# A change to a kernel

A Trainium2 kernel in Tile for eight cores. Each change is traced through the code before it is run; then its result is given, and at the end why.

## The inputs

From the reference program:

~~~python
D_MODEL = 2048
BATCH = 1
SEQ = 256
DEPTH = 2
GRID_W = 64
N_MIXERS = 2
HEAD_DIM = 128
A_HEADS = 16
A_KV_HEADS = 4
ROPE_THETA = 10000.0
A_Q_BLOCK = 128
A_QKV_WIDTH = (A_HEADS + 2 * A_KV_HEADS) * HEAD_DIM
B_GROUPS = ((128, 1), (512, 4), (2048, 16))
B_HEADS_PER_GROUP = 8
B_Q_BLOCK = 64
B_WIDTH = len(B_GROUPS) * B_HEADS_PER_GROUP * HEAD_DIM
B_QKV_WIDTH = 3 * B_WIDTH
REL_BUCKETS = 32
REL_MAX_DISTANCE = 1024
D_FF = 5632
CONV_WIDTH = 3
EPS = 1e-6
NEG_INF = -1e30
N_A_LAYERS = (DEPTH + 1) // 2
N_B_LAYERS = DEPTH // 2
kernel_name = "hybrid_axial_gqa_dilated_convffn_encoder"
_drawn_inputs = setup_float32
def setup_float32(seed: int = 0) -> dict:
    key = jax.random.key(0)
    ks = jax.random.split(key, 16)
    f32 = jnp.float32
    nrm = lambda k, shape, sc: jax.random.normal(k, shape, f32) * sc
    return {
        "x": jax.random.normal(ks[0], (BATCH, SEQ, D_MODEL), f32),
        "a_w_qkv": nrm(ks[1], (N_A_LAYERS, D_MODEL, A_QKV_WIDTH), D_MODEL ** -0.5),
        "a_w_o": nrm(ks[2], (N_A_LAYERS, A_HEADS * HEAD_DIM, D_MODEL), (A_HEADS * HEAD_DIM) ** -0.5),
        "a_q_gain": 1.0 + nrm(ks[3], (N_A_LAYERS, HEAD_DIM), 0.02),
        "a_k_gain": 1.0 + nrm(ks[4], (N_A_LAYERS, HEAD_DIM), 0.02),
        "b_w_qkv": nrm(ks[5], (N_B_LAYERS, D_MODEL, B_QKV_WIDTH), D_MODEL ** -0.5),
        "b_w_o": nrm(ks[6], (N_B_LAYERS, B_WIDTH, D_MODEL), B_WIDTH ** -0.5),
        "rel_bias": nrm(ks[7], (REL_BUCKETS, len(B_GROUPS) * B_HEADS_PER_GROUP), 0.5),
        "mix_norm": 1.0 + nrm(ks[8], (DEPTH, D_MODEL), 0.02),
        "ffn_norm": 1.0 + nrm(ks[9], (DEPTH, D_MODEL), 0.02),
        "w_up": nrm(ks[10], (DEPTH, D_MODEL, 2 * D_FF), D_MODEL ** -0.5),
        "conv_w": nrm(ks[11], (DEPTH, CONV_WIDTH, 2 * D_FF), CONV_WIDTH ** -0.5),
        "conv_b": nrm(ks[12], (DEPTH, 2 * D_FF), 0.01),
        "w_down": nrm(ks[13], (DEPTH, D_FF, D_MODEL), D_FF ** -0.5),
        "final_norm": 1.0 + nrm(ks[14], (D_MODEL,), 0.02),
    }
def setup_float32(seed=0):
    import zlib
    import numpy as np
    out = dict(_drawn_inputs(seed))
    spreads = {}
    factors = {'a_q_gain': 8.0,
     'a_k_gain': 8.0,
     'mix_norm': 8.0,
     'conv_b': 5.507,
     'final_norm': 21.625,
     'ffn_norm': 4.929,
     'rel_bias': 3.565}
    for name, (base, spread) in spreads.items():
        noise = np.random.default_rng([zlib.crc32(name.encode()), seed]).standard_normal(out[name].shape)
        drawn = base * np.exp(spread * noise) if base else spread * noise
        out[name] = __import__('jax').numpy.asarray(drawn.astype(out[name].dtype))
    for name, factor in factors.items():
        out[name] = (out[name] * factor).astype(out[name].dtype)
    return out
def setup_inputs():
    return {k: jnp.asarray(v).astype(jnp.bfloat16) for k, v in setup_float32(0).items()}
~~~

## The kernel

This version passes the check below.

~~~python
import math
import ml_dtypes
import numpy as np
import concourse.bass as bass
from concourse import mybir
BF = mybir.dt.bfloat16
F32 = mybir.dt.float32
F16 = mybir.dt.float16
I32 = mybir.dt.int32
ALU = mybir.AluOpType
ACTF = mybir.ActivationFunctionType
AX = mybir.AxisListType
G8 = [list(range(8))]
ALL = ("core_a", "core_b", "hbm")
EPS = 1e-6
SCALE = 128 ** -0.5
NEG = -1e30
FF = 704
def input_shard_spec():
    return {
        "a_w_o": (None, None, ALL),
        "b_w_o": (None, None, ALL),
        "w_down": (None, ALL, None),
        "ffn_norm": (None, ALL),
        "final_norm": (ALL,),
    }
def _bf(a):
    return np.ascontiguousarray(np.asarray(a, np.float32).astype(ml_dtypes.bfloat16))
def _bucket(rel):
    nb, max_exact = 16, 8
    base = np.where(rel > 0, nb, 0)
    n = np.abs(rel)
    nf = np.maximum(n, 1).astype(np.float32)
    large = max_exact + (
        np.log(nf / np.float32(max_exact)) / np.float32(math.log(1024 / max_exact)) * np.float32(nb - max_exact)
    ).astype(np.int32)
    large = np.minimum(large, nb - 1)
    return base + np.where(n < max_exact, n, large)
def _rope_tables():
    pos = np.arange(256)
    inv = (10000.0 ** (-np.arange(32, dtype=np.float64) / 32)).astype(np.float32)
    rows = (pos // 64).astype(np.float32)[:, None] * inv[None]
    cols = (pos % 64).astype(np.float32)[:, None] * inv[None]
    t = [np.cos(rows), np.cos(cols), np.sin(rows), np.sin(cols), -np.sin(rows), -np.sin(cols)]
    return np.stack(t, axis=1).astype(np.float32)
def kernel(tc, ins, outs):
    nc = tc.nc
    out = outs[0]
    ident_np = np.eye(128)
    c_ident = nc.inline_tensor(_bf(np.stack([ident_np, ident_np[::-1]], axis=1)), name="c_ident")
    c_rope = nc.inline_tensor(np.ascontiguousarray(_rope_tables().reshape(2, 128, 6, 32).transpose(1, 0, 2, 3)), name="c_rope")
    delta = np.arange(511) - 255
    oh = np.zeros((32, 512), np.float32)
    oh[_bucket(delta), np.arange(511)] = 1.0
    c_oh = nc.inline_tensor(_bf(oh), name="c_oh")
    mk = np.full((24, 512), NEG, np.float32)
    for g, dil in enumerate((1, 4, 16)):
        ok = (np.abs(delta) <= 64 * dil) & (delta % dil == 0)
        mk[g * 8:(g + 1) * 8, :511][:, ok] = 0.0
    c_mask = nc.inline_tensor(mk, name="c_mask")
    with tc.sbuf_pool(name="const", bufs=1) as cp, tc.sbuf_pool(name="wts", bufs=1) as wp, \
            tc.sbuf_pool(name="big", bufs=1) as bp, tc.sbuf_pool(name="work", bufs=2) as kp, \
            tc.psum_pool(name="ps", bufs=7) as pp, tc.psum_pool(name="pw", bufs=1) as pw, \
            tc.tile_pool(name="dr", bufs=1, space=bass.MemoryType.DRAM) as dp:
        def bank(shape=(128, 512), dt=F32, name="bk"):
            return pp.tile(list(shape), dt, name=name, tag="bk")
        chain = []
        def after(inst, on, why):
            tc.add_manual_dep(inst.ins, on.ins.name, mybir.DependencyInfo(mybir.DependencyClass.Sync, mybir.DependencyReason.DATA), reason=why)
        def load(out_, in_, depth=3):
            d = nc.sync.dma_start(out=out_, in_=in_)
            if len(chain) >= depth:
                after(d, chain[-depth], "pace")
            chain.append(d)
            return d
        gates = {}
        def opens(name, inst):
            for d in gates.pop(name, []):
                after(d, inst, name)
        ordered = tc.manual_schedule(engines={mybir.EngineType.PE, mybir.EngineType.DVE, mybir.EngineType.Activation, mybir.EngineType.SP})
        ordered.__enter__()
        x_sb = [bp.tile([128, 2048], BF, name=f"x_sb{t}", tag=("A", "A2")[t]) for t in range(2)]
        ident = cp.tile([128, 2, 128], BF, name="ident")
        idb = ident[:, 0, :]
        flip = ident[:, 1, :]
        grow0 = cp.tile([16, 128], BF, name="grow0")
        grow = cp.tile([8, 128], BF, name="grow")
        rope = bp.tile([128, 2, 6, 32], F32, name="rope", tag="oy0")
        gqk = cp.tile([128, 2, 128], BF, name="gqk")
        nc.sync.dma_start(out=x_sb[0][:], in_=ins["x"][0, 0:128, :])
        pid = nc.sync.partition_id()
        nc.scalar.dma_start(out=ident[:], in_=c_ident[:, :, :])
        nc.scalar.dma_start(out=grow0[:], in_=ins["mix_norm"][0, :].rearrange("(k p) -> k p", p=128))
        identf = cp.tile([128, 128], F32, name="identf")
        wqa = wp.tile([128, 16, 512], BF, name="wqa", tag="wqa")
        aq = ins["a_w_qkv"]
        kv = pid // 2
        chunks = ((0, 4), (4, 8), (8, 12), (12, 14), (14, 16))
        for c, (k0, k1) in enumerate(chunks):
            rows = slice(k0 * 128, k1 * 128)
            ks = slice(k0, k1)
            nc.sync.dma_start(out=wqa[:, ks, 0:256], in_=aq[0, rows, bass.ds(pid * 256, 256)].rearrange("(k p) c -> p k c", p=128))
            nc.sync.dma_start(out=wqa[:, ks, 256:384], in_=aq[0, rows, bass.ds(kv * 128 + 2048, 128)].rearrange("(k p) c -> p k c", p=128))
            nc.sync.dma_start(out=wqa[:, ks, 384:512], in_=aq[0, rows, bass.ds(kv * 128 + 2560, 128)].rearrange("(k p) c -> p k c", p=128))
            if c == 0:
                nc.sync.dma_start(out=x_sb[1][:], in_=ins["x"][0, 128:256, :])
            if c == 2:
                nc.sync.dma_start(out=gqk[:, 0, :], in_=ins["a_q_gain"][0, :].partition_broadcast(128))
                nc.sync.dma_start(out=gqk[:, 1, :], in_=ins["a_k_gain"][0, :].partition_broadcast(128))
                nc.sync.dma_start(out=rope[:], in_=c_rope[:, :, :, :])
        def small(out_, in_):
            nc.sync.dma_start(out=out_, in_=in_)
        xres = cp.tile([128, 2, 256], BF, name="xres")
        small(xres[:], ins["x"][0, :, bass.ds(pid * 256, 256)].rearrange("(t p) c -> p t c", p=128))
        small(grow[0:4, :], ins["ffn_norm"][:, :].rearrange("l (k p) -> (l k) p", p=128))
        small(grow[4:6, :], ins["mix_norm"][1, bass.ds(pid * 256, 256)].rearrange("(k p) -> k p", p=128))
        gfin = cp.tile([128, 256], BF, name="gfin")
        onesw = bp.tile([128, 512], BF, name="onesw", tag="warm")
        nc.vector.memset(onesw[:], 1.0)
        onesf = cp.tile([128, 128], F32, name="onesf")
        nc.vector.memset(onesf[:], 1.0)
        oneb = cp.tile([128, 1], BF, name="oneb")
        nc.vector.memset(oneb[:], 1.0)
        nhalf = cp.tile([128, 4], F32, name="nhalf")
        nc.vector.memset(nhalf[:], -0.5)
        dummy = cp.tile([128, 1], F32, name="dummy")
        def warm(n, cols=512):
            a = onesw[:, 0:128]
            wbank = pw.tile([128, 512], F32, name="wbank", tag="pw")
            for _ in range(n):
                nc.tensor.matmul(wbank[:, 0:cols], a, onesw[:, 0:cols], start=True, stop=True)
        def preload(func):
            nc.scalar.activation(dummy[:], nhalf[:, 0:1], func)
        idh = cp.tile([128, 128], F16, name="idh")
        nc.vector.tensor_copy(idh[:], idb)
        nc.gpsimd.tensor_copy(identf[:], idb)
        ssx = cp.tile([128, 2], F32, name="ssx")
        junk = bp.tile([128, 2048], BF, name="junk", tag="hx0")
        xT = [bp.tile([128, 16, 128], BF, name=f"xT{t}", tag=("B", "B2")[t]) for t in range(2)]
        wqs = wqa[:].bitcast(F16)
        gTa = cp.tile([128, 16], F32, name="gTa")
        pq = [bank(), bank()]
        def x_in(t):
            nc.scalar.activation(junk[:], x_sb[t][:], ACTF.Square, accum_out=ssx[:, t:t + 1])
            for gk in range(2):
                pt = bank([128, 8, 128], BF)
                for k in range(8):
                    kb = gk * 8 + k
                    nc.tensor.transpose(pt[:, k, :], x_sb[t][:, kb * 128:(kb + 1) * 128], idb)
                nc.vector.tensor_copy(xT[t][:, gk * 8:(gk + 1) * 8, :], pt[:])
        def qkv_mm(c, t):
            for kb in range(*chunks[c]):
                nc.tensor.matmul(pq[t][:], xT[t][:, kb, :], wqs[:, kb, :], start=kb == 0, stop=kb == 15)
        def fold(c):
            for kb in range(*chunks[c]):
                nc.vector.tensor_scalar(wqs[:, kb, :], wqa[:, kb, :], gTa[:, kb:kb + 1], None, ALU.mult)
        preload(ACTF.Exp)
        warm(8)
        x_in(0)
        pg = bank([128, 16], BF)
        nc.tensor.transpose(pg[:], grow0[:], idb[0:16, 0:16])
        nc.vector.tensor_copy(gTa[:], pg[:])
        fold(0)
        warm(5)
        qkv_mm(0, 0)
        x_in(1)
        qkv_mm(0, 1)
        tab = [bp.tile([128, 2, 3, 128], F32, name=f"tab{t}", tag=("act", "qkT")[t]) for t in range(2)]
        def tables(t):
            for hh, gi in ((0, 0), (2, 1)):
                g4 = gqk[:, gi, :].rearrange("p (a b c) -> p a b c", a=2, b=2)
                cv_ = tab[t][:, 0, hh, :].rearrange("p (a b c) -> p a b c", a=2, b=2)
                sv_ = tab[t][:, 1, hh, :].rearrange("p (a b c) -> p a b c", a=2, b=2)
                nc.gpsimd.tensor_tensor(cv_, rope[:, t, 0:2, :].unsqueeze(2).to_broadcast([128, 2, 2, 32]), g4, ALU.mult)
                nc.gpsimd.tensor_tensor(sv_, rope[:, t, 2:6, :].rearrange("p (b a) c -> p a b c", b=2), g4, ALU.mult)
            nc.scalar.copy(tab[t][:, :, 1, :], tab[t][:, :, 0, :])
        rstd = cp.tile([128, 2], F32, name="rstd")
        fold(1)
        for t in range(2):
            qkv_mm(1, t)
        epsv = cp.tile([128, 2], F32, name="epsv")
        nc.vector.tensor_scalar(rstd[:], ssx[:], 1.0 / 2048, EPS, ALU.mult, ALU.add)
        nc.vector.tensor_scalar(epsv[:], rstd[:], EPS, None, ALU.mult)
        nc.gpsimd.tensor_tensor(rstd[:], rstd[:], nhalf[:, 0:2], ALU.pow)
        fold(2)
        qkv_mm(2, 0)
        fold(3)
        qkv_mm(3, 0)
        qkv_mm(2, 1)
        fold(4)
        for t in range(2):
            tables(t)
        qkv_mm(4, 0)
        qkv_mm(3, 1)
        qkv_mm(4, 1)
        stok = cp.tile([128, 2], F32, name="stok")
        sinv = cp.tile([128, 2], F32, name="sinv")
        sbc = cp.tile([128, 256], F32, name="sbc")
        nc.vector.tensor_scalar(stok[:].bitcast(I32), rstd[:].bitcast(I32), 0x7F800000, None, ALU.bitwise_and)
        nc.vector.reciprocal(sinv[:], stok[:])
        dg0 = [kp.tile([128, 128], F32, name="dg") for _ in range(2)]
        for t in range(2):
            nc.vector.tensor_scalar(dg0[t][:], identf[:], stok[:, t:t + 1], None, ALU.mult)
        woa = [bp.tile([128, 8, 256], BF, name=f"woa{i}", tag=("A", "A2")[i]) for i in range(2)]
        crow = cp.tile([88, 128], BF, name="crow")
        cw = ins["conv_w"].rearrange("l t n -> (l t) n")
        cb = ins["conv_b"]
        aux = bp.tile([32, 2048], BF, name="aux", tag="B")
        oh_sb = aux[:, 0:512]
        ln = aux[0:24, 512:1024]
        mask_sb = aux[0:24, 1024:2048].bitcast(F32)
        rb = cp.tile([32, 24], BF, name="rb")
        smalls = []
        for gv in range(2):
            for lt in range(6):
                smalls.append((crow[gv * 30 + lt * 5:gv * 30 + lt * 5 + 5, :], cw[lt, bass.ds(pid * FF + gv * 5632, 640)].rearrange("(c p) -> c p", p=128)))
            smalls.append((crow[60:66, gv * 64:(gv + 1) * 64], cw[:, bass.ds(pid * FF + gv * 5632 + 640, 64)]))
            for l in range(2):
                smalls.append((crow[66 + gv * 10 + l * 5:71 + gv * 10 + l * 5, :], cb[l, bass.ds(pid * FF + gv * 5632, 640)].rearrange("(c p) -> c p", p=128)))
            smalls.append((crow[86:88, gv * 64:(gv + 1) * 64], cb[:, bass.ds(pid * FF + gv * 5632 + 640, 64)]))
        smalls += [(oh_sb, c_oh[:, :]), (mask_sb, c_mask[:, :]), (rb[:], ins["rel_bias"][:, :]), (gfin[:], ins["final_norm"][:].partition_broadcast(128))]
        def some_small(n):
            for _ in range(min(n, len(smalls))):
                small(*smalls.pop(0))
        def load_up(l):
            w = wp.tile([128, 16, 2 * FF], BF, name=f"wup{l}", tag="wup")
            w5 = wp.tile([128, 16, 128], BF, name=f"w5{l}", tag="w5")
            for r in range(8):
                for gv in range(2):
                    d = load(w[:, r * 2:(r + 1) * 2, gv * FF:(gv + 1) * FF],
                         ins["w_up"][l, r * 256:(r + 1) * 256, bass.ds(pid * FF + gv * 5632, FF)].rearrange("(k p) c -> p k c", p=128))
                    n = 2 * r + gv
                    if n >= (8, 8)[l]:
                        gates.setdefault(f"up{l}", []).append(d)
                    elif n >= 4:
                        gates.setdefault(("o0", "y0")[l], []).append(d)
                    some_small(2)
            return w, w5
        def load_down(l):
            w = wp.tile([128, 6, 2048], BF, name=f"wdn{l}", tag="wdn")
            for c in range(5):
                for h in range(2):
                    load(w[:, c, h * 1024:(h + 1) * 1024], ins["w_down"][l, c * 128:(c + 1) * 128, h * 1024:(h + 1) * 1024])
            load(w[0:64, 5, :], ins["w_down"][l, 640:704, :])
            return w
        for i in range(2):
            for h in range(2):
                load(woa[i][:, h * 4:h * 4 + 4], ins["a_w_o"][0, i * 1024 + h * 512:i * 1024 + h * 512 + 512].rearrange("(k p) c -> p k c", p=128))
                some_small(2)
        wup0 = load_up(0)
        some_small(99)
        qT = bp.tile([128, 3, 256], F32, name="qTa", tag="qTa")
        va = cp.tile([128, 2, 128], F16, name="va")
        cs = cp.tile([128, 2, 3], F32, name="cs")
        scq = cp.tile([128, 2, 2], F32, name="scq")
        nscq = cp.tile([128, 2, 2], F32, name="nscq")
        rq = [kp.tile([128, 3, 128], F32, name="t1", tag="wa") for _ in range(2)]
        rt = [kp.tile([128, 3, 128], F32, name="t2", tag="wb") for _ in range(2)]
        ptq = [bank([128, 2, 128], F32) for _ in range(2)]
        ptk = bank([128, 2, 128], F32)
        def head_ssq(t, heads):
            for hh in heads:
                nc.scalar.activation(junk[:, hh * 128:(hh + 1) * 128], pq[t][:, hh * 128:(hh + 1) * 128], ACTF.Square, accum_out=cs[:, t, hh:hh + 1])
        def rope_mul(t, h0, h1):
            n = h1 - h0
            qk = pq[t][:, h0 * 128:h1 * 128]
            nc.vector.tensor_tensor(rq[t][:, h0:h1], qk.rearrange("p (h d) -> p h d", h=n), tab[t][:, 0, h0:h1], ALU.mult)
            t2v = rt[t][:, h0:h1].rearrange("p h (a b c) -> p (h a) b c", a=2, b=2)
            qv = qk.rearrange("p (x b c) -> p x b c", x=2 * n, b=2)
            sgv = tab[t][:, 1, h0:h1].rearrange("p h (a b c) -> p (h a) b c", a=2, b=2)
            for b in range(2):
                nc.vector.tensor_tensor(t2v[:, :, b, :], qv[:, :, 1 - b, :], sgv[:, :, 1 - b, :], ALU.mult)
        def rope_add(t, h0, h1):
            nc.vector.tensor_tensor(rq[t][:, h0:h1], rq[t][:, h0:h1], rt[t][:, h0:h1], ALU.add)
        def head_rstd(h0, h1):
            c = cs[:, :, h0:h1]
            nc.vector.scalar_tensor_tensor(c, c, 1.0 / 128, epsv[:].unsqueeze(2).to_broadcast([128, 2, h1 - h0]), ALU.mult, ALU.add)
            nc.gpsimd.tensor_tensor(c, c, nhalf[:].rearrange("p (t h) -> p t h", t=2)[:, :, 0:h1 - h0], ALU.pow)
        def k_out(t):
            kk = kp.tile([128, 128], F32, name="kk", tag="dg")
            nc.vector.tensor_scalar(kk[:], rq[t][:, 2, :], cs[:, t, 2:3], None, ALU.mult)
            nc.tensor.transpose(ptk[:, t, :], kk[:], identf[:])
        def q_out(t):
            for hh in range(2):
                nc.tensor.transpose(ptq[t][:, hh, :], rq[t][:, hh, :], identf[:])
        def q_copy(t):
            cp_ = nc.scalar.copy if t == 0 else nc.vector.tensor_copy
            cp_(qT[:, 0:2, t * 128:(t + 1) * 128], ptq[t][:, 0:2])
        hres = cp.tile([128, 2, 256], F32, name="hres")
        gT = cp.tile([128, 8], F32, name="gT")
        prx = bank([128, 520], BF)
        prv = prx[:, 0:512].rearrange("p (j t f) -> p j t f", j=2, t=2)
        for t in range(2):
            for j in range(2):
                nc.tensor.transpose(prv[:, j, t, :], xres[:, t, j * 128:(j + 1) * 128], idb)
        nc.tensor.transpose(prx[:, 512:518], grow[0:6, :], idb[0:6, 0:6])
        pb0 = bank([128, 256], F32)
        for t in range(2):
            nc.tensor.matmul(pb0[:, t * 128:(t + 1) * 128], onesf[:], dg0[t][:], start=True, stop=True)
        def v_copy(t):
            nc.scalar.activation(va[:, t, :], pq[t][:, 384:512], ACTF.Copy, scale=rstd[:, t:t + 1])
        head_ssq(0, (2,))
        rope_mul(0, 0, 3)
        head_ssq(1, (2,))
        head_rstd(2, 3)
        rope_add(0, 0, 3)
        head_ssq(0, (0, 1))
        v_copy(0)
        warm(2)
        q_out(0)
        q_copy(0)
        rope_mul(1, 2, 3)
        rope_add(1, 2, 3)
        head_ssq(1, (0, 1))
        warm(1)
        k_out(0)
        k_out(1)
        nc.scalar.copy(qT[:, 2, :], ptk[:].rearrange("p t q -> p (t q)"))
        head_rstd(0, 2)
        nc.scalar.copy(sbc[:], pb0[:])
        nc.scalar.copy(hres[:], prx[:, 0:512].rearrange("p (j n) -> p j n", j=2))
        nc.scalar.copy(gT[:, 0:6], prx[:, 512:518])
        rope_mul(1, 0, 2)
        v_copy(1)
        rope_add(1, 0, 2)
        nc.vector.tensor_scalar(scq[:], cs[:, :, 0:2], SCALE, None, ALU.mult)
        nc.vector.tensor_scalar(nscq[:], scq[:], -1.0, None, ALU.mult)
        def allgather(dst, src, stream):
            with tc.collective(replica_groups=G8, shared_outs=[dst], sems=1, stream=stream) as cc:
                (recv,) = cc.sems
                inc = cc.remote_dma_broadcast_einops(dst, src, remote_sem=recv, repeat="R p f -> S p R f")
                cc.wait_inc(recv, inc, acquire=[dst])
        def alltoall(dst, src, stream):
            with tc.collective(replica_groups=G8, shared_outs=[dst], sems=1, stream=stream) as cc:
                (recv,) = cc.sems
                inc = cc.remote_dma_broadcast_einops(dst, src, remote_sem=recv, rearrange="R p (S f) -> S p R f")
                cc.wait_inc(recv, inc, acquire=[dst])
        psc = [None, None]
        pA = [kp.tile([128, 2, 256], F16, name="pA", tag="wa") for _ in range(2)]
        mxA = cp.tile([128, 2, 2], F32, name="mxA")
        lsA = cp.tile([128, 2, 2], F32, name="lsA")
        pTA = [kp.tile([128, 2, 2, 128], F16, name="pT", tag="wb") for _ in range(2)]
        def a_max(t, hh):
            m = mxA[:, t, hh:hh + 1]
            nc.vector.tensor_reduce(m, psc[t][hh][:], AX.X, ALU.max)
            nc.vector.tensor_tensor(m, m, nscq[:, t, hh:hh + 1], ALU.mult)
            nc.scalar.activation(pA[t][:, hh, :], psc[t][hh][:], ACTF.Exp, bias=m, scale=scq[:, t, hh:hh + 1], accum_out=lsA[:, t, hh:hh + 1])
        def a_norm(t, hh):
            nc.vector.reciprocal(lsA[:, t, hh:hh + 1], lsA[:, t, hh:hh + 1])
            nc.vector.tensor_scalar(pA[t][:, hh, :], pA[t][:, hh, :], lsA[:, t, hh:hh + 1], None, ALU.mult)
        oall = [None, None]
        def a_tail(t):
            a_tail1(t)
            a_tail2(t)
        def a_tail1(t):
            pt = [bank([128, 2, 128], F16) for _ in range(2)]
            for kb in range(2):
                for hh in range(2):
                    nc.tensor.transpose(pt[kb][:, hh, :], pA[t][:, hh, kb * 128:(kb + 1) * 128], idh[:])
            nc.vector.tensor_copy(pTA[t][:, 0], pt[0][:])
            nc.scalar.copy(pTA[t][:, 1], pt[1][:])
        def a_tail2(t):
            po = bank([128, 256], F32)
            for kb in range(2):
                nc.tensor.matmul(po[:], va[:, kb, :], pTA[t][:, kb].rearrange("p h q -> p (h q)"), start=kb == 0, stop=kb == 1)
            osend = kp.tile([128, 256], F16, name="osend", tag="wc")
            opens(f"o{t}", nc.vector.tensor_copy(osend[:], po[:]))
            orecv = bp.tile([128, 8, 256], F16, name=f"oall{t}", tag=f"oy{t}")
            allgather(orecv[:], osend[:], f"s{t}")
            oall[t] = orecv
        def a_scores(t):
            psc[t] = [bank([128, 256], F32) for _ in range(2)]
            for hh in range(2):
                nc.tensor.matmul(psc[t][hh][:], qT[:, hh, t * 128:(t + 1) * 128], qT[:, 2, :], start=True, stop=True)
        a_scores(0)
        q_out(1)
        warm(3)
        a_max(0, 0)
        a_max(0, 1)
        q_copy(1)
        a_scores(1)
        a_norm(0, 0)
        a_norm(0, 1)
        a_tail1(0)
        a_max(1, 0)
        a_tail2(0)
        a_max(1, 1)
        a_norm(1, 0)
        a_norm(1, 1)
        warm(10)
        hx = []
        def wo_a(t, between=None):
            wo_stage(lambda kb: woa[kb // 8][:, kb % 8], oall[t], 2, t, lambda r, m: 2 * r + m, 0, f"s{t + 2}", hx, "up0", between)
        def wo_mm(w, xall, nper, t, kb_of, between=None):
            pha = bank([128, 512], F32)
            ph = [pha[:, 0:128], pw.tile([128, 128], F32, name="phb", tag="pw")[:]]
            for j in range(2):
                nc.tensor.matmul(ph[j], identf[:], hres[:, j, t * 128:(t + 1) * 128], start=True, stop=False)
            for j in range(2):
                n = 0
                for r in range(8):
                    for m in range(nper):
                        nc.tensor.matmul(ph[j], w(kb_of(r, m))[:, j * 128:(j + 1) * 128], xall[:, r, m * 128:(m + 1) * 128],
                                         start=False, stop=n == 8 * nper - 1)
                        n += 1
                if j == 0 and between is not None:
                    between()
            return ph, pha[:, 256:257]
        def wo_stage(w, xall, nper, t, kb_of, gain_col, stream, hd, gate, between=None):
            ph, pss = wo_mm(w, xall, nper, t, kb_of, between)
            steps = wo_rest(ph, pss, t, gain_col, stream, hd, gate)
            next(steps)
            if t == 0:
                next(steps)
            else:
                trail.append(steps)
        trail = []
        def send_hx1():
            next(trail.pop())
        def wo_rest(ph, pss, t, gain_col, stream, hd, gate):
            msg = kp.tile([128, 258], F16, name="msg", tag="msgj0")
            sq = kp.tile([128, 2, 128], BF, name="sq", tag="sqj0")
            ts = slice(t * 128, (t + 1) * 128)
            for j in range(2):
                nc.scalar.activation(sq[:, j, :], ph[j], ACTF.Square)
                nc.vector.scalar_tensor_tensor(msg[:, j * 128:(j + 1) * 128], ph[j], gT[:, gain_col + j:gain_col + j + 1], sbc[:, ts], ALU.mult, ALU.mult)
                nc.vector.tensor_copy(hres[:, j, ts], ph[j])
            yield
            for j in range(2):
                mm = nc.tensor.matmul(pss, sq[:, j, :], oneb[:], start=j == 0, stop=j == 1)
            nc.scalar.copy(msg[:, 256:258].bitcast(F32), pss)
            recv = bp.tile([128, 8, 258], F16, name=f"hx{t}", tag=f"hx{t}")
            allgather(recv[:].bitcast(F32), msg[:].bitcast(F32), stream)
            hd.append(recv)
            yield
        def rstd_row(recv_ssq, dst_row, t):
            nc.vector.tensor_reduce(dst_row, recv_ssq, AX.X, ALU.add)
            nc.vector.tensor_scalar(dst_row, dst_row, 1.0 / 2048, EPS, ALU.mult, ALU.add)
            nc.gpsimd.tensor_tensor(dst_row, dst_row, nhalf[:, 0:1], ALU.pow)
            nc.vector.tensor_tensor(dst_row, dst_row, sinv[:, t:t + 1], ALU.mult)
        def rstd_diag(dst_row):
            dg = kp.tile([128, 128], F32, name="dg")
            nc.vector.tensor_scalar(dg[:], identf[:], dst_row, None, ALU.mult)
            return dg
        def rstd_bc(dg, dst_col):
            pb = bank([128, 128], F32)
            nc.tensor.matmul(pb[:], onesf[:], dg[:], start=True, stop=True)
            nc.scalar.copy(dst_col, pb[:])
        def ssq_view(recv, off):
            return recv[:, :, off:off + 2].bitcast(F32).rearrange("p r o -> p (r o)")
        def up_stage(l, hx, w, hooks):
            rrow = kp.tile([128, 2], F32, name="rrow")
            rbc = kp.tile([128, 256], F32, name="rbc")
            pu = [bank([128, 2, 256], F32) for _ in range(6)]
            def lhs(i, gv, kb):
                if i < 5:
                    return w[0][:, kb, gv * FF + i * 128:gv * FF + (i + 1) * 128]
                return w[1][:, kb, :]
            act = bp.tile([128, 6, 256], F16, name=f"act{l}", tag="act")
            for r in range(8):
                for gv in range(2):
                    nc.vector.tensor_copy(w[1][:, 2 * r:2 * r + 2, gv * 64:(gv + 1) * 64], w[0][:, 2 * r:2 * r + 2, gv * FF + 640:gv * FF + 704])
                if r in hooks:
                    hooks[r]()
                if r == 7:
                    rstd_row(ssq_view(hx[1], 256), rrow[:, 1:2], 1)
                    dgs.append(rstd_diag(rrow[:, 1:2]))
                for i in range(6):
                    for gv in range(2 if i < 5 else 1):
                        for j in range(2):
                            mu = nc.tensor.matmul(pu[i][:, gv, 0:128], lhs(i, gv, 2 * r + j), hx[0][:, r, j * 128:(j + 1) * 128],
                                                  start=r == 0 and j == 0 and gv == 0, stop=r == 7 and j == 1, skip_group_check=True)
                            opens(f"up{l}", mu)
                if r == 1:
                    rstd_row(ssq_view(hx[0], 256), rrow[:, 0:1], 0)
                    dgs = [rstd_diag(rrow[:, 0:1])]
            rstd_bc(dgs[0], rbc[:, 0:128])
            order = (5, 0, 1, 2, 3, 4)
            st = {}
            def wcol(i, gv, tap):
                if i < 5:
                    col = gv * 30 + l * 15 + tap * 5 + i if tap < 3 else 66 + gv * 10 + l * 5 + i
                else:
                    col = 60 + l * 3 + tap if tap < 3 else 86 + l
                return cvT[:, col:col + 1]
            def conv1(i):
                for gv in range(2 if i < 5 else 1):
                    us = kp.tile([128, 256], F32, name=f"us{gv}")
                    nc.vector.tensor_tensor(us[:], pu[i][:, gv, :], rbc[:], ALU.mult)
                    c = kp.tile([128, 256], F32, name=f"cv{gv}", bufs=3)
                    bias = wcol(i, gv, 3) if i == 5 else 0.0
                    nc.scalar.activation(c[:], us[:], ACTF.Identity, bias=bias, scale=wcol(i, gv, 1))
                    d = None
                    if i in (0, 1, 2, 3):
                        d = kp.tile([128, 256], F32, name=f"cd{gv}", tag=("wa", "wb")[gv])
                        nc.scalar.activation(d[:], us[:], ACTF.Identity, scale=wcol(i, gv, 2))
                    st[i, gv] = (us, c, d)
            def conv2(i):
                for gv in range(2 if i < 5 else 1):
                    us, c, d = st[i, gv]
                    nc.vector.scalar_tensor_tensor(c[:, 1:256], us[:, 0:255], wcol(i, gv, 0), c[:, 1:256], ALU.mult, ALU.add)
                    if d is not None:
                        nc.gpsimd.tensor_tensor(c[:, 0:255], c[:, 0:255], d[:, 1:256], ALU.add)
                    else:
                        nc.vector.scalar_tensor_tensor(c[:, 0:255], us[:, 1:256], wcol(i, gv, 2), c[:, 0:255], ALU.mult, ALU.add)
            def silu(i):
                c = st[i, 0][1]
                if i < 5:
                    nc.scalar.activation(c[:], c[:], ACTF.Silu, bias=wcol(i, 0, 3))
                else:
                    nc.scalar.activation(c[0:64, :], c[0:64, :], ACTF.Silu)
                    vl = kp.tile([128, 256], F32, name="vl", tag="wc")
                    nc.scalar.copy(vl[0:64, :], c[64:128, :])
                    st[i, 1] = vl
            def glu(i):
                c = st[i, 0][1]
                if i < 5:
                    nc.vector.scalar_tensor_tensor(act[:, i, :], st[i, 1][1][:], wcol(i, 1, 3), c[:], ALU.add, ALU.mult)
                else:
                    nc.vector.tensor_tensor(act[0:64, 5, :], c[0:64, :], st[i, 1][0:64, :], ALU.mult)
            for n, i in enumerate(order):
                for gv in range(2 if i < 5 else 1):
                    for r in range(8):
                        for j in range(2):
                            nc.tensor.matmul(pu[i][:, gv, 128:256], lhs(i, gv, 2 * r + j), hx[1][:, r, j * 128:(j + 1) * 128],
                                             start=False, stop=r == 7 and j == 1, skip_group_check=True)
                    if n == 0 and gv == 0:
                        rstd_bc(dgs[1], rbc[:, 128:256])
                if n > 1:
                    silu(order[n - 2])
                conv1(i)
                if n > 0:
                    conv2(order[n - 1])
                if n > 1:
                    glu(order[n - 2])
            silu(order[4])
            conv2(order[5])
            glu(order[4])
            silu(order[5])
            glu(order[5])
            return act
        def down_mm(j, act, w, pd, cs_):
            for c in cs_:
                for s_ in range(8):
                    np_ = 64 if c == 5 else 128
                    nc.tensor.matmul(pd[s_ // 2][:, s_ % 2, :], w[0:np_, c, s_ * 256 + j * 128:s_ * 256 + (j + 1) * 128], act[0:np_, c, :],
                                     start=c == 5 and s_ % 2 == 0, stop=c == 4, skip_group_check=True)
        def down_send(l, j, pd):
            snd = bp.tile([128, 8, 256], F16, name=f"snd{l}{j}", tag="B" if j == 0 else "B2")
            for s2 in range(4):
                if s2 % 2 == 0:
                    nc.scalar.copy(snd[:, 2 * s2:2 * s2 + 2, :], pd[s2][:])
                else:
                    last = nc.vector.tensor_copy(snd[:, 2 * s2:2 * s2 + 2, :], pd[s2][:])
            opens(f"snd{j}", last)
            rcv = bp.tile([128, 8, 256], F16, name=f"rcv{l}{j}", tag="A" if j == 0 else "A2")
            alltoall(rcv[:], snd[:].rearrange("p s f -> p (s f)"), f"s{j}")
            return rcv
        def down_reduce(j, rcv, gain_col):
            pr = bank([128, 256], F32)
            nc.tensor.matmul(pr[:], identf[:], hres[:, j, :], start=True, stop=False)
            for r in range(8):
                nc.tensor.matmul(pr[:], idh[:], rcv[:, r, :], start=False, stop=r == 7)
            msg = kp.tile([128, 260], F16, name=f"msgj{j}")
            sq = kp.tile([128, 256], BF, name=f"sqj{j}")
            def square():
                nc.scalar.activation(sq[:], pr[:], ACTF.Square)
            if j == 1:
                square()
            mm = nc.vector.scalar_tensor_tensor(msg[:, 0:256], pr[:], gT[:, gain_col + j:gain_col + j + 1], sbc[:], ALU.mult, ALU.mult)
            if j == 0:
                square()
            nc.vector.tensor_copy(hres[:, j, :], pr[:])
            return msg, sq
        def ssq_mm(sqs):
            pss = bank([128, 2], F32)
            for t in range(2):
                for j in range(2):
                    nc.tensor.matmul(pss[:, t:t + 1], sqs[j][:, t * 128:(t + 1) * 128], oneb[:], start=j == 0, stop=j == 1)
            return pss
        wo_a(0)
        a_tail1(1)
        a_tail2(1)
        preload(ACTF.Silu)
        cvT = cp.tile([128, 88], F32, name="cvT")
        lines = dp.tile([24, 512], BF, name="lines")
        def mid0():
            pc = bank([128, 88], BF)
            warm(2)
            nc.tensor.transpose(pc[:], crow[:], idb[0:88, 0:88])
            nc.vector.tensor_copy(cvT[:], pc[:])
            pl = bank([24, 512], F32)
            nc.tensor.matmul(pl[:], rb[:], oh_sb, start=True, stop=True)
            nc.vector.tensor_tensor(ln, pl[:], mask_sb, ALU.add)
        mid0()
        warm(8)
        wdn = load_down(0)
        small(lines[:], ln)
        act = up_stage(0, hx, wup0, {3: lambda: wo_a(1), 4: send_hx1})
        wqb = wp.tile([128, 16, 9, 128], BF, name="wqb", tag="wqb")
        wqv = wqb[:].rearrange("p (r j) n c -> p r j n c", j=2)
        for j in range(2):
            for j9 in ((0, 1, 3, 4, 6, 7, 2, 5, 8) if j == 0 else (1, 4, 7, 0, 3, 6, 2, 5, 8)):
                src = ins["b_w_qkv"][0, :, bass.ds(pid * 128 + j9 * 1024, 128)].rearrange("(r j p) c -> p r j c", j=2, p=128)
                for h in range(2):
                    d = load(wqv[:, h * 4:h * 4 + 4, j, j9, :], src[:, h * 4:h * 4 + 4, j, :], depth=4)
                    if j == 1 and j9 in (0, 3, 6, 2, 5, 8):
                        gates.setdefault("snd1", []).append(d)
        mflip = cp.tile([128, 3, 384], BF, name="mflip")
        for g in range(3):
            base_ap = lines[bass.ds(pid + g * 8, 1), 0:384]
            small(mflip[:, g, :], bass.AP(base_ap.tensor, base_ap.offset, [[1, 128], [1, 384]], dep_tracking_offset=0))
        wob = wp.tile([128, 24, 256], BF, name="wob", tag="wqa")
        for c in range(4):
            d = load(wob[:, c * 6:(c + 1) * 6], ins["b_w_o"][0, c * 768:(c + 1) * 768].rearrange("(k p) c -> p k c", p=128))
            gates.setdefault("qkv1", []).append(d)
        preload(ACTF.Exp)
        wup1 = load_up(1)
        pd = [bank([128, 2, 256], F32) for _ in range(4)]
        down_mm(0, act, wdn, pd, (5, 0, 1, 2, 3, 4))
        rcv0 = down_send(0, 0, pd)
        pd = [bank([128, 2, 256], F32) for _ in range(4)]
        down_mm(1, act, wdn, pd, (5, 0, 1, 2))
        msg0, sq0 = down_reduce(0, rcv0, 4)
        hj = [bp.tile([128, 8, 256], F16, name="hj0", tag="hx0"), bp.tile([128, 8, 260], F16, name="hj1", tag="hx1")]
        allgather(hj[0][:].bitcast(F32), msg0[:, 0:256].bitcast(F32), "s2")
        down_mm(1, act, wdn, pd, (3, 4))
        rcv1 = down_send(0, 1, pd)
        wdn = load_down(1)
        pqk = [bank([128, 2, 256], F32) for _ in range(3)]
        pv = [bank([128, 384], F32) for _ in range(2)]
        def qk_mm(j, g, c, c0=0, c1=256):
            for r in range(8):
                mm = nc.tensor.matmul(pqk[g][:, c, c0:c1], wqb[:, 2 * r + j, 3 * g + c, :], hj[j][:, r, c0:c1],
                                      start=j == 0 and c == 0 and c0 == 0 and r == 0, stop=j == 1 and r == 7, skip_group_check=True)
                if j == 1:
                    opens("qkv1", mm)
        def v_mm(j, t):
            for r in range(8):
                nc.tensor.matmul(pv[t][:].rearrange("p (g d) -> p g d", g=3), hj[j][:, r, t * 128:(t + 1) * 128],
                                 wqb[:, 2 * r + j, :, :].rearrange("p (g c) d -> p g c d", c=3)[:, :, 2, :],
                                 start=j == 0 and r == 0, stop=j == 1 and r == 7)
        warm(4)
        for g in range(2):
            qk_mm(0, g, 0, 0, 128)
            qk_mm(0, g, 1)
        msg1, sq1 = down_reduce(1, rcv1, 4)
        qk_mm(0, 2, 0, 0, 128)
        pss = ssq_mm((sq0, sq1))
        nc.vector.tensor_copy(msg1[:, 256:260].bitcast(F32), pss[:])
        allgather(hj[1][:].bitcast(F32), msg1[:].bitcast(F32), "s3")
        qk_mm(0, 2, 1)
        v_mm(0, 0)
        v_mm(0, 1)
        rrow = kp.tile([128, 2], F32, name="rrow")
        rbc = kp.tile([128, 256], F32, name="rbc")
        sv = hj[1][:, :, 256:260].bitcast(F32)
        dgs = []
        for t in range(2):
            rstd_row(sv[:, :, t], rrow[:, t:t + 1], t)
            dgs.append(rstd_diag(rrow[:, t:t + 1]))
        qkT = bp.tile([128, 3, 2, 256], F16, name="qkT", tag="qkT")
        vb = bp.tile([128, 2, 3, 128], F16, name="vb", tag="qTa")
        rbq = kp.tile([128, 256], F32, name="rbq", tag="cv0", bufs=3)
        def k_scale(g):
            nc.vector.tensor_tensor(qkT[:, g, 1, :], pqk[g][:, 1, :], rbc[:], ALU.mult)
        def q_scale(g, t):
            ts = slice(t * 128, (t + 1) * 128)
            nc.vector.tensor_tensor(qkT[:, g, 0, ts], pqk[g][:, 0, ts], rbq[:, ts], ALU.mult)
        for g in range(3):
            qk_mm(1, g, 1)
        for t in range(2):
            rstd_bc(dgs[t], rbc[:, t * 128:(t + 1) * 128])
        nc.vector.tensor_scalar(rbq[:], rbc[:], SCALE, None, ALU.mult)
        for g in range(3):
            qk_mm(1, g, 0, 0, 128)
            k_scale(g)
            q_scale(g, 0)
        psA = [None, None]
        psB = [None, None]
        pB = [kp.tile([128, 3, 256], F16, name="pB", tag="wa") for _ in range(2)]
        lsB = [None, None]
        def b_scores(t):
            psA[t] = bank([128, 2, 256], F32)
            psB[t] = bank([128, 256], F32)
            for g in range(3):
                dst = psA[t][:, g, :] if g < 2 else psB[t][:]
                nc.tensor.matmul(dst, qkT[:, g, 0, t * 128:(t + 1) * 128], qkT[:, g, 1, :], start=True, stop=False)
                nc.tensor.matmul(dst, flip, mflip[:, g, 128 - 128 * t:384 - 128 * t], start=False, stop=True)
        def b_max(t):
            mx3 = kp.tile([128, 2], F32, name="mx3")
            nc.vector.tensor_reduce(mx3[:, 0:1], psA[t][:], AX.XY, ALU.max)
            nc.vector.tensor_reduce(mx3[:, 1:2], psB[t][:], AX.X, ALU.max)
            mx = kp.tile([128, 1], F32, name="mxB")
            nc.vector.tensor_reduce(mx[:], mx3[:], AX.X, ALU.max)
            nc.vector.tensor_scalar(mx[:], mx[:], -1.0, None, ALU.mult)
            lsB[t] = kp.tile([128, 2], F32, name="lsB")
            nc.scalar.activation(pB[t][:, 0:2, :], psA[t][:], ACTF.Exp, bias=mx[:], accum_out=lsB[t][:, 0:1])
            nc.scalar.activation(pB[t][:, 2, :], psB[t][:], ACTF.Exp, bias=mx[:], accum_out=lsB[t][:, 1:2])
        def b_norm(t):
            l1 = kp.tile([128, 1], F32, name="l1")
            nc.vector.tensor_tensor(l1[:], lsB[t][:, 0:1], lsB[t][:, 1:2], ALU.add)
            nc.vector.reciprocal(l1[:], l1[:])
            nc.vector.tensor_scalar(pB[t][:], pB[t][:], l1[:], None, ALU.mult)
        yall = [None, None]
        pTB = [None, None]
        def b_tail1(t):
            pt = [bank([128, 2, 2, 128], F16), bank([128, 2, 128], F16)]
            pT = kp.tile([128, 3, 2, 128], F16, name="pTB", tag="wb")
            for g in range(3):
                for kb in range(2):
                    dst = pt[0][:, g, kb, :] if g < 2 else pt[1][:, kb, :]
                    nc.tensor.transpose(dst, pB[t][:, g, kb * 128:(kb + 1) * 128], idh[:])
            nc.vector.tensor_copy(pT[:, 0:2], pt[0][:])
            nc.scalar.copy(pT[:, 2], pt[1][:])
            pTB[t] = pT
        def b_tail2(t):
            pT = pTB[t]
            po = bank([128, 3, 128], F32)
            for g in range(3):
                for kb in range(2):
                    nc.tensor.matmul(po[:, g, :], vb[:, kb, g, :], pT[:, g, kb, :], start=kb == 0, stop=kb == 1)
            ysend = kp.tile([128, 384], F16, name="ysend", tag="wc")
            mm = nc.vector.tensor_copy(ysend[:], po[:].rearrange("p g q -> p (g q)"))
            opens(f"y{t}", mm)
            yall[t] = bp.tile([128, 8, 384], F16, name=f"yall{t}", tag=f"oy{t}")
            allgather(yall[t][:], ysend[:], f"s{t}")
        def v_out(t):
            nc.scalar.activation(vb[:, t].rearrange("p g d -> p (g d)"), pv[t][:], ACTF.Copy, scale=rrow[:, t:t + 1])
        warm(2)
        b_scores(0)
        b_max(0)
        for t in range(2):
            v_mm(1, t)
            v_out(t)
        b_norm(0)
        b_tail1(0)
        for g in range(2):
            qk_mm(0, g, 0, 128, 256)
        b_tail2(0)
        qk_mm(0, 2, 0, 128, 256)
        for g in range(3):
            qk_mm(1, g, 0, 128, 256)
            q_scale(g, 1)
        hx = []
        def wo_b(t, between=None):
            wo_stage(lambda kb: wob[:, kb], yall[t], 3, t, lambda r, m: m * 8 + r, 2, f"s{t + 2}", hx, "up1", between)
        b_scores(1)
        b_max(1)
        b_norm(1)
        wo_b(0)
        b_tail1(1)
        b_tail2(1)
        preload(ACTF.Silu)
        warm(5)
        stf = cp.tile([128, 2], F32, name="stf")
        eps2 = cp.tile([128, 2], F32, name="eps2")
        nc.vector.tensor_scalar(stf[:], stok[:], 2048 ** -0.5, None, ALU.mult)
        nc.vector.tensor_tensor(eps2[:], stok[:], stok[:], ALU.mult)
        nc.vector.tensor_scalar(eps2[:], eps2[:], EPS / 8, None, ALU.mult)
        act = up_stage(1, hx, wup1, {3: lambda: wo_b(1), 4: send_hx1})
        def fdown_mm(t, pd, cs_):
            for c in cs_:
                for q in range(4):
                    np_ = 64 if c == 5 else 128
                    nc.tensor.matmul(pd[q][:], act[0:np_, c, t * 128:(t + 1) * 128], wdn[0:np_, c, q * 512:(q + 1) * 512], start=c == 5, stop=c == 4)
        def fsend(t, pd):
            snd = bp.tile([128, 8, 256], F16, name=f"fsnd{t}", tag=("B", "B2")[t])
            for q in range(4):
                src = pd[q][:].rearrange("p (s f) -> p s f", s=2)
                if q % 2 == 0:
                    nc.scalar.copy(snd[:, 2 * q:2 * q + 2, :], src)
                else:
                    nc.vector.tensor_copy(snd[:, 2 * q:2 * q + 2, :], src)
            rcv = bp.tile([128, 8, 256], F16, name=f"frcv{t}", tag=("A", "A2")[t])
            alltoall(rcv[:], snd[:].rearrange("p s f -> p (s f)"), f"s{t}")
            return rcv
        def fresid(t):
            pr = [bank([128, 128], F32) for _ in range(2)]
            for j in range(2):
                nc.tensor.matmul(pr[j][:], hres[:, j, t * 128:(t + 1) * 128], identf[:], start=True, stop=False)
            return pr
        def freduce(t, pr, rcv):
            fin = kp.tile([128, 262], F16, name="fin", tag="wc")
            nc.vector.tensor_copy(fin[:, 260:262].bitcast(F32), eps2[:, t:t + 1])
            ssq = fin[:, 256:260].bitcast(F32)
            for j in range(2):
                for r in range(8):
                    nc.tensor.matmul(pr[j][:], idh[:], rcv[:, r, j * 128:(j + 1) * 128], start=False, stop=r == 7)
            def scale(j):
                nc.vector.scalar_tensor_tensor(fin[:, j * 128:(j + 1) * 128], pr[j][:], stok[:, t:t + 1], gfin[:, j * 128:(j + 1) * 128], ALU.mult, ALU.mult)
            def square(j):
                nc.scalar.activation(junk2[:], pr[j][:], ACTF.Square, scale=stf[:, t:t + 1], accum_out=ssq[:, j:j + 1])
            scale(0)
            square(1)
            square(0)
            scale(1)
            frecv = bp.tile([128, 8, 262], F16, name=f"frecv{t}", tag=f"hx{t}")
            allgather(frecv[:].bitcast(F32), fin[:].bitcast(F32), f"s{t + 2}")
            return frecv
        def fout(t, frecv):
            fr = kp.tile([128, 1], F32, name="fr")
            nc.vector.tensor_reduce(fr[:], frecv[:, :, 256:262].bitcast(F32), AX.XY, ALU.add)
            nc.gpsimd.tensor_tensor(fr[:], fr[:], nhalf[:, 0:1], ALU.pow)
            osb = bp.tile([128, 2048], BF, name=f"osb{t}", tag=("oy0", "oy1")[t])
            for n, (a, b) in enumerate(((0, 2), (2, 5), (5, 8))):
                cols = slice(a * 256, b * 256)
                nc.vector.tensor_scalar(osb[:, cols].rearrange("p (r f) -> p r f", r=b - a), frecv[:, a:b, 0:256], fr[:], None, ALU.mult)
                q = nc.scalar if n == 1 else nc.sync
                q.dma_start(out=out[0, t * 128:(t + 1) * 128, cols], in_=osb[:, cols])
        junk2 = kp.tile([128, 128], BF, name="junk2", tag="dg")
        pd = [bank([128, 512], F32) for _ in range(4)]
        fdown_mm(0, pd, (5, 0, 1, 2, 3, 4))
        rcv0 = fsend(0, pd)
        pd = [bank([128, 512], F32) for _ in range(4)]
        fdown_mm(1, pd, (5,))
        pr0 = fresid(0)
        fdown_mm(1, pd, (0, 1))
        fr0 = freduce(0, pr0, rcv0)
        fdown_mm(1, pd, (2, 3, 4))
        rcv1 = fsend(1, pd)
        pr1 = fresid(1)
        warm(8)
        fout(0, fr0)
        fr1 = freduce(1, pr1, rcv1)
        fout(1, fr1)
        ordered.__exit__(None, None, None)
~~~

## The check

Each version is built for the chip and then run in the instruction-level simulator with its race detector on. The run must end, and the outputs must be finite and agree with the reference within bounds. A version can fail by a data race, a semaphore race, a deadlock, NaN or inf, wrong values, a read of memory that it has not written, or a refusal by the build. The simulator fills memory that was never written with NaN and refuses most reads of bytes that still belong to an earlier tile. Tile gives a tile its slot at its first write; tiles of one tag take their slots in the order in which the code first writes them, while other ready work may be reordered; a deadlock over slots is found when the kernel is built.

## Change 1, to the kernel above

~~~diff
--- before.py
+++ after.py
@@ -184,9 +184,9 @@
         nc.gpsimd.tensor_tensor(rstd[:], rstd[:], nhalf[:, 0:2], ALU.pow)
         fold(2)
         qkv_mm(2, 0)
+        qkv_mm(2, 1)
         fold(3)
         qkv_mm(3, 0)
-        qkv_mm(2, 1)
         fold(4)
         for t in range(2):
             tables(t)
@@ -202,7 +202,8 @@
         for t in range(2):
             nc.vector.tensor_scalar(dg0[t][:], identf[:], stok[:, t:t + 1], None, ALU.mult)
         woa = [bp.tile([128, 8, 256], BF, name=f"woa{i}", tag=("A", "A2")[i]) for i in range(2)]
-        crow = cp.tile([88, 128], BF, name="crow")
+        crow = bp.tile([16, 768], BF, name="crow", tag="hx1")
+        nc.gpsimd.memset(crow[:], 0.0)
         cw = ins["conv_w"].rearrange("l t n -> (l t) n")
         cb = ins["conv_b"]
         aux = bp.tile([32, 2048], BF, name="aux", tag="B")
@@ -212,12 +213,11 @@
         rb = cp.tile([32, 24], BF, name="rb")
         smalls = []
         for gv in range(2):
-            for lt in range(6):
-                smalls.append((crow[gv * 30 + lt * 5:gv * 30 + lt * 5 + 5, :], cw[lt, bass.ds(pid * FF + gv * 5632, 640)].rearrange("(c p) -> c p", p=128)))
-            smalls.append((crow[60:66, gv * 64:(gv + 1) * 64], cw[:, bass.ds(pid * FF + gv * 5632 + 640, 64)]))
-            for l in range(2):
-                smalls.append((crow[66 + gv * 10 + l * 5:71 + gv * 10 + l * 5, :], cb[l, bass.ds(pid * FF + gv * 5632, 640)].rearrange("(c p) -> c p", p=128)))
-            smalls.append((crow[86:88, gv * 64:(gv + 1) * 64], cb[:, bass.ds(pid * FF + gv * 5632 + 640, 64)]))
+            n = (704, 640)[gv]
+            smalls.append((crow[gv * 6:gv * 6 + 6, 0:n], cw[:, bass.ds(pid * FF + gv * 5632, n)]))
+            smalls.append((crow[12 + gv * 2:14 + gv * 2, 0:n], cb[:, bass.ds(pid * FF + gv * 5632, n)]))
+        smalls.append((crow[6:12, 704:768], cw[:, bass.ds(pid * FF + 5632 + 640, 64)]))
+        smalls.append((crow[14:16, 704:768], cb[:, bass.ds(pid * FF + 5632 + 640, 64)]))
         smalls += [(oh_sb, c_oh[:, :]), (mask_sb, c_mask[:, :]), (rb[:], ins["rel_bias"][:, :]), (gfin[:], ins["final_norm"][:].partition_broadcast(128))]
         def some_small(n):
             for _ in range(min(n, len(smalls))):
@@ -230,9 +230,9 @@
                     d = load(w[:, r * 2:(r + 1) * 2, gv * FF:(gv + 1) * FF],
                          ins["w_up"][l, r * 256:(r + 1) * 256, bass.ds(pid * FF + gv * 5632, FF)].rearrange("(k p) c -> p k c", p=128))
                     n = 2 * r + gv
-                    if n >= (8, 8)[l]:
+                    if n >= 8:
                         gates.setdefault(f"up{l}", []).append(d)
-                    elif n >= 4:
+                    elif n >= (6, 4)[l]:
                         gates.setdefault(("o0", "y0")[l], []).append(d)
                     some_small(2)
             return w, w5
@@ -478,11 +478,8 @@
             order = (5, 0, 1, 2, 3, 4)
             st = {}
             def wcol(i, gv, tap):
-                if i < 5:
-                    col = gv * 30 + l * 15 + tap * 5 + i if tap < 3 else 66 + gv * 10 + l * 5 + i
-                else:
-                    col = 60 + l * 3 + tap if tap < 3 else 86 + l
-                return cvT[:, col:col + 1]
+                row = gv * 6 + l * 3 + tap if tap < 3 else 12 + gv * 2 + l
+                return cvT[:, i, row:row + 1]
             def conv1(i):
                 for gv in range(2 if i < 5 else 1):
                     us = kp.tile([128, 256], F32, name=f"us{gv}")
@@ -582,13 +579,17 @@
         a_tail1(1)
         a_tail2(1)
         preload(ACTF.Silu)
-        cvT = cp.tile([128, 88], F32, name="cvT")
+        cvT = cp.tile([128, 6, 16], F32, name="cvT")
         lines = dp.tile([24, 512], BF, name="lines")
         def mid0():
-            pc = bank([128, 88], BF)
+            pc = bank([128, 6, 16], BF)
             warm(2)
-            nc.tensor.transpose(pc[:], crow[:], idb[0:88, 0:88])
-            nc.vector.tensor_copy(cvT[:], pc[:])
+            for i in range(6):
+                nc.tensor.transpose(pc[:, i, :], crow[:, i * 128:(i + 1) * 128], idb[0:16, 0:16])
+            nc.vector.tensor_copy(cvT[:, 0:5], pc[:, 0:5])
+            nc.vector.tensor_copy(cvT[0:64, 5], pc[0:64, 5])
+            nc.vector.tensor_copy(cvT[64:128, 5, 0:6], pc[64:128, 5, 6:12])
+            nc.vector.tensor_copy(cvT[64:128, 5, 12:14], pc[64:128, 5, 14:16])
             pl = bank([24, 512], F32)
             nc.tensor.matmul(pl[:], rb[:], oh_sb, start=True, stop=True)
             nc.vector.tensor_tensor(ln, pl[:], mask_sb, ALU.add)
~~~

### Trace

1. The diff, hunk by hunk.
- `qkv_mm(2, 1)` moves ahead of `fold(3)` and `qkv_mm(3, 0)` on the PE queue; it touches `pq[1]`, `xT[1]` and `wqs`.
- `crow` leaves pool `cp` as [88, 128] and becomes [16, 768] in `bp`, tag "hx1", with a GpSimd memset.
- The `smalls` list for conv weights and biases shrinks from 20 DMAs to 6, with new rows and columns.
- The gate thresholds become `n >= 8` and `n >= (6, 4)[l]`.
- `wcol` indexes `cvT[:, i, row]`.
- `cvT` becomes [128, 6, 16]; `mid0` does six transposes into `pc` [128, 6, 16] and four copies.

2. The moved matmuls. PE order is now (2,0), (2,1), (3,0), (4,0), (3,1), (4,1). For t=1 the chunks run 0, 1, 2, 3, 4, so kb goes 0..15 with `start=kb == 0` first and `stop=kb == 15` last. `qkv_mm(2, 1)` reads `wqs[:, 8:12]`, which `fold(2)` writes on DVE; that line still precedes it. DVE order is fold(2), fold(3), fold(4), and no fold waits on these matmuls because the kb ranges differ. `pq[0]` and `pq[1]` are separate banks, so interleaving groups clears nobody's bits. The order of the sums is the same as before. Nothing is left open here.

3. Tag "hx1" as home of `crow`. Who else writes that slot? Later come `hx1` from `wo_rest` at t=1 (8*258*2 = 4128 bytes), `hj1` (4160) and `frecv1` (4192). `crow` needs 1536 bytes, so the slot does not grow; `cp` loses 256 bytes and `cvT` gains 32. `junk` has "hx0", so it does not collide. `crow` is first written by its memset, ahead of any other tile of the tag.

4. Can peers write hx1 while `crow` is still in use? Last readers of `crow` are the six transposes of `mid0()`, placed before `act = up_stage(0, ...)`. The receive tile is first written by the allgather reached through `4: send_hx1`, four r-trips into `up_stage`. The slot's release depends on the transposes, so the collective on this core cannot start with the tile until they finish. A remote core's write into it needs this core's readiness. `tc.collective(..., shared_outs=[dst])` is where that handshake sits: a collective has ready signals that its peers wait for. `crow`'s own users lead to no later collective, so no slot cycle forms: the PE stream goes mid0, then `up_stage`, then the send.

5. The memset on GpSimd. The target is SBUF, 16 partitions from 0, bf16, which is legal for that engine. It waits on nothing, since the slot is fresh. Every DMA into `crow` is a write after the memset, issued on the SP queue; SP and Pool differ, so the order needs a semaphore, which Tile generates from the overlap of the two writes. Could SP stall forever on it? GpSimd's earlier work is the `rstd` power and `tables`, fed by `gqk` and `rope`, whose loads stand earlier on SP. No loop.

6. The six DMAs, with pid = 7 as the extreme.
- gv=0: n=704, `crow[0:6, 0:704]` from columns 4928..5632; `crow[12:14, 0:704]` from `cb`.
- gv=1: n=640, `crow[6:12, 0:640]` from 10560..11200; `crow[14:16, 0:640]`.
- Tails: `crow[6:12, 704:768]` and `crow[14:16, 704:768]` from 7*704+5632+640 = 11200..11264, the exact end of 2*5632.
Destinations are disjoint. What stays unwritten by DMA is rows 0:6 and 12:14 at 704:768, and rows 6:12 and 14:16 at 640:704. Are those read? The transpose of i=5 reads columns 640:768 on all 16 rows, so yes; `nc.gpsimd.memset(crow[:], 0.0)` has put zeros there.

7. The transposes. Input `crow[:, i*128:(i+1)*128]` is [16, 128], identity `idb[0:16, 0:16]`, output `pc[:, i, :]` [128, 16] bf16. Output i starts at byte 32*i, ending at 192, inside one bank. The Trainium skill states that a transpose of 2-byte elements writes two slots as one 4-byte word and lands properly when runs are unit step, even and 4-byte aligned. Here the run is 16 elements at multiples of 32 bytes, so that holds. It also clears the bank's bits, but nothing accumulates in `pc`.

8. The copies out. `pc` is read by DVE at 4-byte-or-better offsets: copy 3 starts at element 5*16+6 = 86, byte 172; copy 4 at element 94, byte 188. Starts at partitions 0 and 64 match between source and destination. Could a copy run beside transpose 5 in the same bank, a PSUM collision? All six transposes precede all copies in the code, and Tile serialises any same-bank pair of two engines within a tensor, so the first copy waits for the sixth transpose too. The destination pieces do not overlap: chunks 0:5, then chunk 5 on partitions 0:64, then its upper half.

9. `wcol` by numbers. For i=2, gv=1, l=1, tap=0: row 6+3+0 = 9, which is `cw` row l*3+t = 3 of the value half, column 2*128+p; correct. Bias, l=1, gv=1: row 12+2+1 = 15, `cb[1]` of the value half; correct. The conditional covers the whole sum, so tap 3 never adds to 6.
For i=5 only gv=0 is called. Lower half, l=0, tap=1: row 1, partition p holds gate column 640+p. Upper half: `cvT[64:128, 5, 0:6] = pc[64:128, 5, 6:12]`, so row 1 holds `crow[7, 704+p']`, the value tail, p' = p-64. This matches `w5`, whose upper 64 columns are the value half. Bias row 12+l: lower from rows 12:14, upper from 14:16; correct.
Is any unwritten part of `cvT` read? Partitions 64:128 of chunk 5, rows 6:12 and 14:16, are never written. `glu(5)` and `silu(5)` call no `wcol`, and conv1/conv2 use rows 0..5 and 12..13 only. None is read.

10. Gates and smalls. The list now has 6 + 4 = 10 entries. The four `woa` loads pop eight, ending with `oh_sb` and `mask_sb`; the first `load_up` trip pops `rb` and `gfin`. `oh_sb` and `mask_sb` lie in `aux`, tag "B", and wait for `xT[0]`'s last reader, `qkv_mm(4, 0)`. That matmul needs only `wqa` loads issued earlier on SP, so SP resumes.
For l=0, n=6,7 go to "o0", n=8..15 to "up0". `opens("o0", ...)` follows the copy of `osend` in `a_tail2(0)`, which needs no w_up chunk. "up0" opens at the first matmul of `up_stage`, r=0, which reads chunk rows loaded by n=0,1. DVE's `w5` copy for r=4 waits on n=8,9, already released then. For l=1 the thresholds are 4 and 8, as before. No cycle.

11. Weighing. No fault was met on the arithmetic of rows, the legality of operands, the slots or the gates. The riskiest new access is `crow` sharing "hx1" with a tile that peers write; it is closed by `mid0()` standing before `act = up_stage(0, ...)`, together with the collective's readiness on `shared_outs=[dst]`. Second is the read of unfilled corners, closed by the memset. The forecast is that this version should pass.

Verdict before the run: it passes the check (chance of passing: 92 in 100).

### Result

The version passed the check.

## Why change 1 passed

A near version read memory that it had not written, or went out of bounds:

~~~text
concourse.bass_interp.WorkerFailure: Worker process crashed during simulation: 1 (exit code 1), 2 (exit code 1), 3 (exit code 1), 4 (exit code 1), 5 (exit code 1), 6 (exit code 1), 7 (exit code 1), 8 (exit code 1)
Worker 1 raised ValueError: crow_310: access pattern [[640, 6], [1, 640]] at element offset 0, with 2-byte elements, spans bytes [0, 1280) of each partition, counted from the tensor's first byte there, but the tensor's bytes there are [0, 256). On trn2 a run past the end does not wrap into the next partition: it lands on whatever is allocated after the tensor in the same one. Keep the access inside the tensor, or allocate one tensor that covers the whole range
[cut]
~~~

From that version to this one (the hunks that bear on the fault; 2 others are left out):

~~~diff
--- before.py
+++ after.py
@@ -203,5 +203,6 @@
             nc.vector.tensor_scalar(dg0[t][:], identf[:], stok[:, t:t + 1], None, ALU.mult)
         woa = [bp.tile([128, 8, 256], BF, name=f"woa{i}", tag=("A", "A2")[i]) for i in range(2)]
-        crow = cp.tile([88, 128], BF, name="crow")
+        crow = bp.tile([16, 768], BF, name="crow", tag="hx1")
+        nc.gpsimd.memset(crow[:], 0.0)
         cw = ins["conv_w"].rearrange("l t n -> (l t) n")
         cb = ins["conv_b"]
@@ -213,11 +214,9 @@
         smalls = []
         for gv in range(2):
-            cols = slice(gv * 64, (gv + 1) * 64)
-            main = bass.ds(pid * FF + gv * 5632, 640)
-            tail = bass.ds(pid * FF + gv * 5632 + 640, 64)
-            smalls.append((crow[gv * 30:gv * 30 + 30, :].rearrange("(l c) p -> l c p", l=6), cw[:, main].rearrange("l (c p) -> l c p", p=128)))
-            smalls.append((crow[60:66, cols], cw[:, tail]))
-            smalls.append((crow[66 + gv * 10:76 + gv * 10, :].rearrange("(l c) p -> l c p", l=2), cb[:, main].rearrange("l (c p) -> l c p", p=128)))
-            smalls.append((crow[86:88, cols], cb[:, tail]))
+            n = (704, 640)[gv]
+            smalls.append((crow[gv * 6:gv * 6 + 6, 0:n], cw[:, bass.ds(pid * FF + gv * 5632, n)]))
+            smalls.append((crow[12 + gv * 2:14 + gv * 2, 0:n], cb[:, bass.ds(pid * FF + gv * 5632, n)]))
+        smalls.append((crow[6:12, 704:768], cw[:, bass.ds(pid * FF + 5632 + 640, 64)]))
+        smalls.append((crow[14:16, 704:768], cb[:, bass.ds(pid * FF + 5632 + 640, 64)]))
         smalls += [(oh_sb, c_oh[:, :]), (mask_sb, c_mask[:, :]), (rb[:], ins["rel_bias"][:, :]), (gfin[:], ins["final_norm"][:].partition_broadcast(128))]
         def some_small(n):
~~~

The riskiest spot is how the six loads address `crow`. The skill page on DMA states the rule: an SBUF access takes its partitions from dim 0 alone, and a run past the end of the tensor continues in the same partition. The message repeats the second half.

The near version gave the rows a split view, `crow[gv * 30:gv * 30 + 30, :].rearrange("(l c) p -> l c p", l=6)`. Its `c` dim steps whole partitions. Five rows of 128 make the 640 of the message's `[[640, 6], [1, 640]]`, a run of 1280 bytes where `crow` has 256 in each partition.

Here `crow = bp.tile([16, 768], BF, name="crow", tag="hx1")` keeps one conv or bias row in one partition, and `crow[gv * 6:gv * 6 + 6, 0:n]` steps partitions in dim 0 only. The longest run, 704 elements, is 1408 of 1536 bytes; the tails at `704:768` end exactly at 1536.

The passing kernel was safe because it wrote one `lt` at a time, with the `c` blocks as dim 0. The corners that no DMA fills are covered by `nc.gpsimd.memset(crow[:], 0.0)`, and `mid0()` splits the columns by transposes.

On a chip. No chip run of this version is shown, and a pass in the simulator leaves that open.

The trace in hindsight. Step 6 decided it through bounds and disjoint destinations, but it never asked whether partitions come from dim 0 alone, the fault of the near version.

Step 5, "rstd power and `tables`, fed by `gqk` and `rope`": the power is fed by `ssx`, and the `identf` copy is earlier GpSimd work too. Step 10, "needs only `wqa` loads issued earlier on SP": it also needs `x_sb[0]`, and `gTa` from `grow0`, loaded by `nc.scalar.dma_start`. Neither changes the outcome.

Step 4, "lead to no later collective": the transposes do feed later ones, through `cvT`, the convolutions and `act`. No slot cycle forms because they wait for no collective that uses "hx1".

Step 4's readiness of peers rests on the unprinted inside of `tc.collective`. The run reported no race on "hx1" and no deadlock from the moved gates.

To carry over. When rows of an SBUF tile are regrouped for fewer DMAs, write out each SBUF access as step and count: only dim 0 may step partitions, and the rest must fit in the tile's bytes per partition.
